# A change to a kernel

A Trainium2 kernel in Tile. Each change is traced through the code before it is run; then its result is given, and at the end why.

## The inputs

From the reference program:

~~~python
D_MODEL = 1024
BATCH = 1
SEQ = 256
DEPTH = 2
N_A = DEPTH // 2
N_B = DEPTH - N_A
MEM_LEN = 256
MEM_HEADS = 4
MEM_DH = D_MODEL // (2 * MEM_HEADS)
MEM_WIDTH = MEM_HEADS * MEM_DH
GLA_HEADS = 4
GLA_DV = D_MODEL // (2 * GLA_HEADS)
GLA_DK = GLA_DV // 2
GLA_QK = GLA_HEADS * GLA_DK
GLA_V = GLA_HEADS * GLA_DV
GLA_RANK = 16
GLA_TAU = 16.0
GLA_CHUNK = 64
NSA_HEADS = 8
NSA_GROUPS = 2
NSA_HPG = NSA_HEADS // NSA_GROUPS
NSA_DH = D_MODEL // (2 * NSA_HEADS)
NSA_WIDTH = NSA_HEADS * NSA_DH
KV_WIDTH = NSA_GROUPS * NSA_DH
CMP_BLOCK = 32
CMP_STRIDE = 16
CMP_HIDDEN = 256
SEL_BLOCK = 64
SEL_TOPN = 16
WINDOW = 512
Q_BLOCK = 128
FFN_DIM = ((8 * D_MODEL // 3 + 127) // 128) * 128
CONV_WIDTH = 3
EPS = 1e-6
A_PROJ = 2 * GLA_QK + 2 * GLA_V + GLA_RANK + MEM_WIDTH
B_PROJ = NSA_WIDTH + 3 * NSA_HEADS + MEM_WIDTH
SHARED_KV_PROJ = 6 * KV_WIDTH
F32 = jnp.float32
DEPTH_2 = 1
CHUNK = 64
N_META = 16
D_MIX = D_MODEL
D_ATTN = D_MIX // 2
HEAD_DIM = 64
D_POOL = D_MIX - D_ATTN
def setup_inputs(seed=0):
    out = dict(first_inputs(seed))
    for name, value in second_inputs(seed + 1).items():
        if name != "x":
            out[name + "_2"] = value
    return out
def setup_inputs(seed=0):
    import zlib
    import numpy as np
    out = dict(_drawn_inputs(seed))
    spreads = {}
    factors = {'g_mem': 8.0,
     'conv_b': 7.468,
     'a_b_alpha': 8.0,
     'a_g_head': 5.127,
     'g_kv': 8.0,
     'pe_k': 8.0,
     'pe_v': 2.681,
     'q_norm_w_2': 6.156,
     'k_norm_w_2': 8.0}
    for name, (base, spread) in spreads.items():
        noise = np.random.default_rng([zlib.crc32(name.encode()), seed]).standard_normal(out[name].shape)
        drawn = base * np.exp(spread * noise) if base else spread * noise
        out[name] = __import__('jax').numpy.asarray(drawn.astype(out[name].dtype))
    for name, factor in factors.items():
        out[name] = (out[name] * factor).astype(out[name].dtype)
    return out
~~~

## The kernel

This version passes the check below. Parts that the changes do not touch are left out, as marked.

~~~python
import numpy as np
import concourse.bass as bass
import concourse.tile as tile
from concourse import mybir
FT = mybir.dt.float32
FR = mybir.dt.float32r
I32 = mybir.dt.int32
U8 = mybir.dt.uint8
AF = mybir.ActivationFunctionType
OP = mybir.AluOpType
AX = mybir.AxisListType
PSUM = bass.MemoryType.PSUM
D, T, KD, META, LT, FF, NF = 1024, 256, 8, 16, 272, 2816, 22
# ... lines 14 to 23 stand in the diff
    return _blk(name, l, [(c0, 128)])
def _half(name, l, c0):
    return [_blk(name, l, [(c0, 512)])]
def _down(name, l, m):
# ... lines 28 to 35 left out
def _consts():
    c = {}
    i = np.arange(128)
    c["ident"] = np.eye(128, dtype=np.float32)
    c["ones"] = np.ones((128, 128), np.float32)
    c["blk"] = (i[:, None] // 64 == i[None, :] // 64).astype(np.float32)
    c["msuf"] = (i[:, None] > i[None, :]).astype(np.float32)
    lv, mk = [], []
    for s in (64, 32, 16, 8, 4, 2, 1):
        j, t = i[:, None], i[None, :]
        same = j // (2 * s) == t // (2 * s)
        second = (t % (2 * s)) >= s
        mid = (t // (2 * s)) * 2 * s + s
        lv.append((same & np.where(second, (j >= mid) & (j <= t), (j > t) & (j < mid))).astype(np.float32))
        mk.append((same & (j < mid)).astype(np.float32)[:, np.flatnonzero(second[0])])
    mk.append(np.eye(128, dtype=np.float32))
    c["mlev"] = np.concatenate(lv, 1)
    c["mpre"] = (i[:, None] <= i[None, :]).astype(np.float32)
    c["gmask"] = np.concatenate(mk, 1)
    t, s = i[:, None] + 128, np.arange(256)[None, :]
    c["dist"] = np.where(t >= s, t - s, 3.0e38).astype(np.float32)
    bc = []
    for tt in range(2):
        t = i[:, None, None, None] + 128 * tt
        j, g, n = np.arange(4)[None, :, None, None], np.arange(2)[None, None, :, None], np.arange(16)[None, None, None, :]
        d = t - (16 * n + 31)
        slope = 2.0 ** -(4.0 * g + j + 1.0)
        bc.append(np.where((d >= 0) & (n < 15), -slope * d, NEG).astype(np.float32).reshape(128, 128))
    c["distc"] = np.concatenate(bc, 1)
    c["hmask"] = (i[:, None] // 16 == np.arange(8)[None, :]).astype(np.float32)
    r = np.zeros((128, 128), np.float32)
# ... lines 67 to 70 left out
    c["four"] = (i[:, None] % 32 == np.arange(32)[None, :]).astype(np.float32)
    r = np.zeros((128, 128), np.float32)
    r[:16] = np.tile(np.eye(16, dtype=np.float32), (1, 8))
# ... lines 74 to 76 left out
GCONST = {k: CONST.pop(k) for k in ("msuf", "mlev", "mpre", "gmask")}
GMASK = GCONST.pop("gmask")
COFF, _o = {}, 0
for _k, _v in CONST.items():
    COFF[_k] = (_o, _v.shape[1])
    _o += _v.shape[1]
NCONST = _o
VOFF, _o = {}, 0
for _k, _n in (("g_mix0", 8), ("g_mix1", 8), ("g_ffn0", 8), ("g_ffn1", 8), ("g_mem0", 8), ("g_mem1", 8), ("g_kv", 8),
               ("g_final", 8), ("norm1", 8), ("norm2", 8), ("conv_w0", 66), ("conv_w1", 66), ("conv_b0", 22),
               ("conv_b1", 22), ("g_head", 1), ("qn", 1), ("kn", 1), ("pool_scale", 4), ("b_fg", 1), ("pe_k", 16),
               ("pe_v", 16)):
    VOFF[_k] = (_o, _n)
    _o += _n
NVEC = _o
class Ev:
    def __init__(self):
        self.t = None
class Slots:
    def __init__(self, tiles):
        self.free = [(0.0, i, t) for i, t in enumerate(tiles)]
        self.n = len(tiles)
class Op:
    def __init__(self, eng, dur, fn, lat=0.0, table=None):
        self.eng, self.dur, self.fn, self.lat, self.table = eng, dur, fn, lat, table
class Thread:
    def __init__(self, gen, prio, t, n):
        self.gen, self.prio, self.t, self.n, self.item, self.eng, self.done = gen, prio, t, n, None, None, Ev()
LNEXP, EXPTANH, SILU = "natural_log_exp_and_others", "exp_and_others", "silu_and_others"
TABLES = {"Exp": (LNEXP, EXPTANH), "Ln": (LNEXP,), "Silu": (SILU,), "Tanh": (EXPTANH,)}
LOAD, TICK = 1.3, 3.4
HOP = {"P": 0.2, "V": 0.13, "S": 0.17, "G": 0.17, "D": 0.1}
class Sched:
    def __init__(self, nc):
        self.nc, self.exp_set = nc, LNEXP
        self.at = dict.fromkeys("PVSGD", 0.0)
        self.threads, self.now, self.hop, self.n, self.table, self.busy = [], 0.0, 0.0, 0, None, {}
    def spawn(self, gen, prio=5):
        th = Thread(gen, prio, self.now + self.hop, self.n)
        self.n += 1
        self.threads.append(th)
        self.threads.sort(key=lambda x: (x.prio, x.n))
        self._advance(th, None)
        return th.done
    def set(self, ev):
        ev.t = self.now + self.hop
    def give(self, slots, tile):
        slots.free.append((self.now + self.hop, self.n, tile))
        self.n += 1
    def _advance(self, th, value):
        keep = self.now, self.hop
# ... lines 128 to 135 stand in the diff
            self.threads.remove(th)
        self.now, self.hop = keep
    def _settle(self):
        moved = True
        while moved:
            moved = False
            for th in list(self.threads):
                it = th.item
                if it is None or isinstance(it, Op):
                    continue
                if isinstance(it, Slots):
                    if it.free:
                        best = min(it.free, key=lambda f: f[:2])
                        it.free.remove(best)
                        if best[0] > th.t:
                            th.t, th.eng = best[0], None
# ... lines 152 to 154 left out
                evs = [it] if isinstance(it, Ev) else it
                if all(e.t is not None for e in evs):
                    last = max([e.t for e in evs], default=0.0)
                    if last > th.t:
                        th.t, th.eng = last, None
                    self._advance(th, None)
                    moved = True
    def tables(self, name):
        self.table = name
        self.nc.scalar.preload_act_table_set(name)
        self.at["S"] += LOAD
    def array(self, start, dur, share):
        tick = int(start / TICK)
        if self.busy.get(tick - 1, 0.0) < 0.37 * TICK:
            dur *= 2
        left = dur
        while left > 0:
            n = min(left, (tick + 1) * TICK - start)
            self.busy[tick] = self.busy.get(tick, 0.0) + n * share
            left, start, tick = left - n, start + n, tick + 1
        return dur
    def run(self):
        while True:
            self._settle()
            best = None
            for th in self.threads:
                it = th.item
                if not isinstance(it, Op):
                    continue
                hop = 0.0 if th.eng is None or it.eng == th.eng in "PD" else HOP[th.eng]
                start = max(self.at[it.eng], th.t + hop)
                cost = start + (LOAD if it.table and self.table not in TABLES[it.table] else 0.0)
                if best is None or cost < best[0] - 1e-9:
                    best = (cost, start, th)
            if best is None:
                assert not self.threads, [(t.prio, t.gen.__name__, type(t.item)) for t in self.threads]
                return max(self.at.values())
            cost, start, th = best
# ... lines 193 to 199 stand in the diff
            th.t, th.eng = cost + dur + it.lat, it.eng
            self._advance(th, None)
def _n(ap):
    n = 1
    for s in ap.shape[1:]:
        n *= s
    return n
class Eng:
    def __init__(self, name, eng):
        self.name, self.eng = name, eng
    def __getattr__(self, op):
        f = getattr(self.eng, op)
        def make(out, *a, **k):
            n = _n(out)
            table = None
            if self.name == "S":
                if op == "activation":
                    func = str(a[1]).split(".")[-1]
# ... lines 218 to 221 left out
            elif self.name == "V":
                if op == "tensor_reduce":
                    n = _n(a[0])
# ... lines 225 to 232 left out
            return Op(self.name, d, lambda: f(out, *a, **k), table=table)
# ... lines 234 to 236 left out
        self.ev, self.uses, self.hi, self.lo = Ev(), 0, None, None
# ... lines 238 to 256 left out
def _chunks(plan):
    out, n, size = [], 0, 0
    for i, b in enumerate(plan):
        m = sum(c for _, c in b[2])
        for k in range(b[3], b[4]):
            if n + m > size or n // PIECE != (n + m - 1) // PIECE:
                size, n = (256, PIECE, CHUNK)[min(len(out), 2)], 0
                out.append([0, []])
            out[-1][1].append((i, k, n, m))
# ... lines 266 to 278 left out
class Weights:
    def __init__(self, sch, plan, dram, dma, V, S, raw, hi, lo):
        self.sch, self.plan, self.dram, self.dma, self.V, self.S = sch, plan, dram, dma, V, S
        self.raw, self.hi, self.lo = raw, hi, lo
        self.chunks, tiles = [], [[] for _ in plan]
        for n, ts in _chunks(plan):
            parts = [Piece() for _ in range(0, n, PIECE)]
            for i, _, o, m in ts:
                parts[o // PIECE].uses += 1
                tiles[i].append((parts[o // PIECE], o % PIECE, m))
            self.chunks.append((n, parts, Ev()))
        self.blocks = list(zip(plan, tiles))[::-1]
# ... lines 291 to 301 left out
    def _load(self, dst, src, landed):
        yield self.dma(dst, src)
        self.sch.set(landed)
    def _cuts(self):
        for c in range(len(self.chunks)):
            yield self.chunks[c][2]
            n, parts, _, raw = self.chunks[c]
# ... lines 309 to 314 left out
    def _rest(self, p, raw, o, m, left):
        p.lo = yield self.lo
        yield self.V.tensor_sub(p.lo[:, :m], raw[:, o:o + m], p.hi[:, :m].bitcast(FT))
# ... lines 318 to 321 left out
    def get(self, b):
        have, tiles = self.blocks.pop()
        assert have == b, (have, b)
        return tiles
# ... lines 326 to 330 left out
class Set:
    def __init__(self, pair, n=KD, w=T):
        self.pair, self.hi, self.lo = pair, pair[0][:, :, :w], pair[1][:, :, :w]
        self.ev = [Ev() for _ in range(n)]
def body(tc, io):
# ... lines 336 to 338 left out
    V, S, G = Eng("V", nc.vector), Eng("S", nc.scalar), Eng("G", nc.gpsimd)
    P = nc.tensor
    spawn, give = sch.spawn, sch.give
# ... lines 342 to 344 left out
    def slots(pl, n, shape, name, dt=FT):
        return Slots([pl.tile(shape, dt, name=f"{name}{i}") for i in range(n)])
    def dma(dst, src, q=None):
        n = _n(dst) * 4.0 * dst.shape[0]
        return Op("D", 0.05 + n / 370e3, lambda: (q or nc.sync).dma_start(dst, src), lat=2.0)
    def mmcost(lhsT, rhs):
        n = _n(rhs)
        if lhsT.dtype == FR:
            return 0.000425 * n if n >= 256 else 0.213
        return 0.0017 * n if n >= 128 else 0.02 + 0.0008 * _n(lhsT) + 0.0008 * n
    def pe(*calls, side=1):
        def fn():
            for o, a, b, s, e in calls:
                r = P.matmul(o, a, b, start=s, stop=e)
            return r
        cost = [mmcost(a, b) for _, a, b, _, _ in calls]
        op = Op("P", sum(cost) / side, fn)
        op.share = sum(c * a.shape[0] * _n(a) for c, (_, a, _, _, _) in zip(cost, calls)) / 16384.0 / op.dur
        op.n = len(calls)
        return op
    def tr(*calls):
        def fn():
            for o, a, b in calls:
                r = P.transpose(o, a, b)
            return r
        op = Op("P", 0.11 * len(calls), fn)
        op.share = calls[0][1].shape[0] * _n(calls[0][1]) / 16384.0
        op.n = len(calls)
        return op
    base = pool("base")
    W = Weights(sch, _plan(), io["w"], dma, V, S, slots(base, 2, [128, CHUNK], "wraw"),
                slots(base, NP, [128, PIECE], "whi", FR), slots(base, NP, [128, PIECE], "wlo", FR))
    sets = Slots([(base.tile([128, KD, LT], FR, name=f"xh{i}"), base.tile([128, KD, LT], FR, name=f"xl{i}"))
                  for i in range(2)])
    heads = (base.tile([128, KD, T], FR, name="ch"), base.tile([128, KD, T], FR, name="cl"))
    x = base.tile([128, KD, T], FT, name="x")
    mem = base.tile([128, KD, T], FT, name="mem")
    meta = base.tile([128, KD, META], FT, name="meta")
    vec = base.tile([128, NVEC], FT, name="vec")
    cst = base.tile([128, NCONST], FT, name="cst")
    sqs = slots(base, 3, [128, LT], "sqt")
    sums = slots(base, 3, [128, T], "sum")
    norms = Slots([(base.tile([128, 2], FT, name=f"nt{i}"), base.tile([128, T], FT, name=f"nb{i}")) for i in range(3)])
    tiny = slots(base, 12, [128, 32], "tiny")
    diag = slots(base, 1, [128, 2, 128], "dg")
    rb2 = base.tile([128, LT], FT, name="rb2")
    gfn = base.tile([128, KD], FT, name="gfn")
# ... lines 392 to 394 left out
    def v3(t, a, n=None):
        n = n or 512 // a
        return t[:, :a * n].rearrange("p (a b) -> p a b", a=a)
    def C(name):
        o, n = COFF[name]
        return cst[:, o:o + n]
    def vcol(name, i=0):
        o, n = VOFF[name]
        return vec[:, o + i:o + i + 1]
    def vcols(name):
# ... lines 405 to 414 stand in the diff
            for i, (p, o, m) in enumerate(W.get(b)):
                kk = b[3] + i
                yield p.ev, st.ev[kk]
                wh, wl = p.hi[:, o:o + m], p.lo[:, o:o + m]
# ... lines 419 to 422 left out
    def mm3_tok(pss, blocks, st):
        n, k = sum(b[4] - b[3] for b in blocks), 0
        for b in blocks:
            for i, (p, o, m) in enumerate(W.get(b)):
# ... lines 427 to 443 left out
    def proj(b, st, nm, out, ev, scale=None, n=T, rb=None):
        bank = yield acc
        ps = bank[:sum(c for _, c in b[2]), :n]
        yield from mm3(ps, [b], st)
        p = out.shape[0]
        def th():
            yield nm.ev
            r = (nm.rb if rb is None else rb)[:p, :]
            if scale is None:
# ... lines 453 to 458 left out
    def proj_tok(blocks, st, nm, outs, ev):
        bk = []
        for _ in range(2):
            b = yield acc
            bk.append(b)
        n = outs[0].shape[1]
        yield from mm3_tok([b[:, :n] for b in bk], blocks, st)
        def th():
            yield nm.ev
            for tt in range(2):
                yield S.activation(outs[tt], bk[tt][:, :n], AF.Copy, scale=nm.rt[:, tt:tt + 1])
                give(acc, bk[tt])
            sch.set(ev)
        spawn(th(), 2)
    def split(src, hi, lo):
        yield S.copy(hi, src)
        yield V.tensor_sub(lo, src, hi.bitcast(FT))
    def scaled_split(src, g, hi, lo):
        yield S.activation(hi, src, AF.Copy, scale=g)
        yield V.scalar_tensor_tensor(lo, src, g, hi.bitcast(FT), op0=OP.mult, op1=OP.subtract)
    def set_tile(src, g, st, m, after=(), cuts=((0, T, 0),)):
# ... lines 480 to 485 left out
    def rsqrt(v, y, at):
        yield V.tensor_scalar(y.bitcast(I32), v.bitcast(I32), 1, None, op0=OP.logical_shift_right)
        yield V.tensor_scalar(y.bitcast(I32), y.bitcast(I32), -1.0, 1597463007.0, op0=OP.mult, op1=OP.add)
        for _ in range(3):
            yield V.scalar_tensor_tensor(at, y, -0.5, v, op0=OP.mult, op1=OP.mult)
            yield V.tensor_mul(at, at, y)
            yield V.scalar_tensor_tensor(y, at, 1.5, y, op0=OP.add, op1=OP.mult)
# ... lines 493 to 495 left out
        def add(self, src, m, after=(), **kw):
# ... lines 497 to 515 left out
        for tt in range(2):
# ... lines 517 to 520 left out
        for tt in range(2):
# ... lines 522 to 540 left out
    def residual(m, bank, sm, outs, after=()):
# ... lines 542 to 603 left out
    def ffn(l, fs, nm, ready, after, second=False):
        with tc.tile_pool(name=f"ffn{l}", bufs=1, reuse_waits="tile") as pl:
            hid = Set((pl.tile([128, NF, T], FR, name="hh"), pl.tile([128, NF, T], FR, name="hl")), NF)
            fa, fsl, fb = slots(pl, 3, [128, T], "fa"), slots(pl, 3, [128, T], "fs"), slots(pl, 3, [128, T], "fb")
            if not second:
                padded = Slots([])
                def pads():
                    for i in range(3):
                        t = pl.tile([128, T + 2], FT, name=f"pad{i}")
                        yield G.memset(t[:, 0:2], 0.0)
                        give(padded, t)
                spawn(pads(), 1)
            def gate(i, bank, out):
                yield nm.ev
                s = yield fsl
                if second:
# ... lines 620 to 633 left out
                out.append(s)
# ... lines 635 to 645 left out
            for i in range(NF):
                names = ("w_gate_2", "w_up_2") if second else ("w_up", "w_up")
                bank, g = (yield acc), []
                yield from mm3(bank[:, :T], [_std(names[0], 0 if second else l, 128 * i)], fs)
                done = spawn(gate(i, bank, g), 2)
                bank = yield acc
                yield from mm3(bank[:, :T], [_std(names[1], 0 if second else l, (0 if second else FF) + 128 * i)], fs)
# ... lines 653 to 655 left out
            for m in range(8):
                bank = yield acc
                yield from mm3(bank[:, :T], [_down("w_down_2" if second else "w_down", 0 if second else l, m)], hid)
                if m == 7:
                    give(norms, nm.pair)
                after(m, bank)
    x_ev, mem_ev, meta_ev, early_ev, const_ev = [Ev() for _ in range(4)], Ev(), Ev(), Ev(), Ev()
    def load(ev, dst, src, prio=1):
        def th():
            yield dma(dst, src)
            sch.set(ev)
        spawn(th(), prio)
    vec_ev = Ev()
    def gains():
        yield vec_ev
        yield V.tensor_mul(gfn, vcols("g_final"), vcols("norm1"))
    def main():
        load(vec_ev, vec, io["vec"])
        W.start()
        for i in range(4):
            load(x_ev[i], x[:, 2 * i:2 * i + 2, :], io["x"][:, 2 * i:2 * i + 2, :], 1 if i < 2 else 2)
        spawn(gains(), 7)
        load(early_ev, cst[:, :256], io["cst"][:, :256], 3)
        load(const_ev, cst[:, 256:], io["cst"][:, 256:], 7)
        xs, nm = Set((yield sets)), Norm((yield norms))
        sq = yield sums
        sm = Sum(sq)
        for j in range(KD):
            set_tile(x[:, j, :], vcol("g_mix0", j), xs, j, after=(x_ev[j // 2], vec_ev))
            sm.add(x[:, j, :], j, after=(x_ev[j // 2],))
        norm_rows(nm, sm, sq)
        nm_mem = Norm((yield norms))
        heads_a = Set(heads)
        sch.exp_set = "natural_log_exp_and_others"
        with tc.tile_pool(name="gla", bufs=1, reuse_waits="tile") as pl:
            def t_(shape, name, dt=FT):
                return pl.tile(shape, dt, name=name)
            gc, gr = t_([128, 576], "gc", U8), t_([128, 1152], "gr", FR)
            wal = t_([64, 256], "wal")
            e_ = slots(pl, 2, [128, 1024], "ge")
            gc_ev, gr_ev, wal_ev = Ev(), Ev(), Ev()
            def consts():
                yield dma(wal, io["w_alpha"])
                sch.set(wal_ev)
                for a in (0, 576):
                    t = yield e_
                    yield dma(t[:, 0:576], io["gcst"][:, a:a + 576])
                    yield S.copy(gr[:, a:a + 576], t[:, 0:576])
                    give(e_, t)
                sch.set(gr_ev)
                t = yield e_
                yield dma(t[:, 0:576], io["gmask"])
                yield G.tensor_copy(gc, t[:, 0:576])
                give(e_, t)
                sch.set(gc_ev)
            spawn(consts(), 3)
            def late_loads():
                yield gr_ev
                yield dma(mem, io["mem"])
                sch.set(mem_ev)
                yield dma(meta, io["meta"])
# ... lines 717 to 723 left out
            alrT, qT, kT = t_([64, T], "alrT"), t_([128, 2, T], "gq"), t_([128, 2, T], "gk")
            a_ev, q_ev, k_ev = Ev(), [Ev(), Ev()], [Ev(), Ev()]
            yield from proj(ALR, xs, nm, alrT[0:32, :], a_ev)
            lt, la, lh, ll = t_([128, 2, 256], "lt"), t_([128, 2, 256], "la"), t_([128, 2, 256], "lh", FR), t_([128, 2, 256], "ll", FR)
            la_ev = Ev()
            def decay():
# ... lines 730 to 732 left out
                pz = v3(bank, 2)
# ... lines 734 to 743 left out
                yield from proj(_std("a_w_in", 0, 128 * f), xs, nm, qT[:, f, :], q_ev[f], 0.125)
            for f in range(2):
                yield from proj(_std("a_w_in", 0, 256 + 128 * f), xs, nm, kT[:, f, :], k_ev[f])
            at, ax = t_([128, 2, 2, 2, 128], "gat"), t_([128, 2, 2, 128], "gax")
            kx, qx = t_([128, 2, 128], "gkx"), t_([128, 2, 128], "gqx")
            qes = slots(pl, 2, [128, 7, 128], "gqe")
            at_ev, ax_ev, kx_ev = [Ev(), Ev()], Ev(), {}
            def later(a, lv):
                return a.rearrange("p f (n w) -> p f n w", n=1 << lv)[:, :, :, 64 >> lv:]
            def expo(tt, f, out):
                c = slice(tt * 128, tt * 128 + 128)
                yield la_ev, gr_ev
                et = yield e_
                e = et.rearrange("p (a b) -> p a b", a=8)
                qe = yield qes
                for half in range(2):
                    bank = yield att
                    a0 = 128 * tt + 512 * half
                    yield pe(*[(bank, w[:, tt, f * 128:f * 128 + 128], gr[:, a0:a0 + 512], i == 0, i == 1)
# ... lines 763 to 767 left out
                yield V.tensor_mul(qe, e[:, l0:l0 + 7], qT[:, f, None, c].to_broadcast([128, 7, 128]))
                ke = e[:, l0:l0 + 7]
                yield V.tensor_mul(ke, ke, kT[:, f, None, c].to_broadcast([128, 7, 128]))
                if tt == 0:
                    yield V.tensor_mul(kx[:, f, :], e[:, 0], kT[:, f, c])
                else:
                    yield V.tensor_mul(qx[:, f, :], e[:, 7], qT[:, f, c])
                kx_ev[tt, f] = Ev()
                sch.set(kx_ev[tt, f])
                out.append((et, qe, ke))
            def copy_level(tt, lv, bk, left, done):
                for e in range(2):
                    if lv < 7:
                        m = gc[:, None, 64 * lv:64 * lv + 64].to_broadcast([128, 2, 64])
                        m = m.rearrange("p f (n w) -> p f n w", n=1 << lv)
                        o, i = later(at[:, tt, e], lv), later(v3(bk[e], 2, 128), lv)
                    else:
                        o, i, m = at[:, tt, e], v3(bk[e], 2, 128), gc[:, None, 448:576].to_broadcast([128, 2, 128])
                    yield V.copy_predicated(o, m, i)
                    give(att, bk[e])
                left[0] -= 1
                if not left[0]:
                    sch.set(done)
            def levels():
                yield V.memset(at, 0.0)
                for tt in range(2):
# ... lines 794 to 798 left out
                    for lv in range(8):
                        bk = [(yield att), (yield att)]
                        calls = []
                        for f in range(2):
                            et, qe, ke = got[f][0]
                            for e in range(2):
                                r = slice(e * 64, e * 64 + 64)
                                o = bk[e][:, f * 128:f * 128 + 128]
                                if lv < 7:
                                    calls.append((o, ke[r, lv, :], qe[r, lv, :], True, True))
                                else:
                                    calls.append((o, kT[r, f, c], qT[r, f, c], True, True))
                        yield pe(*calls)
                        spawn(copy_level(tt, lv, bk, left, at_ev[tt]), 3)
# ... lines 813 to 815 left out
                bk = [(yield att), (yield att)]
                yield pe(*[(bk[e][:, f * 128:f * 128 + 128], kx[e * 64:e * 64 + 64, f, :], qx[e * 64:e * 64 + 64, f, :], True, True)
                           for f in range(2) for e in range(2)])
                for e in range(2):
                    yield V.tensor_copy(ax[:, e], v3(bk[e], 2, 128))
                    give(att, bk[e])
                sch.set(ax_ev)
            levels_done = spawn(levels(), 3)
            v, v_ev = t_([128, 2, 512], "gv"), Ev()
            yield from proj_tok(_half("a_w_in", 0, 512), xs, nm, [v[:, 0, :], v[:, 1, :]], v_ev)
            sr, r_ev = t_([128, 4, T], "sr"), [Ev() for _ in range(4)]
            for h in range(4):
                yield from proj(_std("a_w_in", 0, 1024 + 128 * h), xs, nm, sr[:, h, :], r_ev[h])
            def out_rows(tt):
# ... lines 830 to 834 left out
                po = v3(bank, 4)
                calls = []
                for h in range(4):
                    calls.append((po[:, h, :], at[:, tt, h % 2, h // 2, :], v[:, tt, h * 128:h * 128 + 128], True, tt == 0))
                    if tt == 1:
                        calls.append((po[:, h, :], ax[:, h % 2, h // 2, :], v[:, 0, h * 128:h * 128 + 128], False, True))
                yield pe(*calls)
# ... lines 842 to 846 left out
                yield V.tensor_mul(on, po, ro[:, :, None].to_broadcast([128, 4, 128]))
# ... lines 848 to 850 left out
                pt = v3(bank, 4)
# ... lines 852 to 870 left out
            mq, mq_ev = t_([128, 4, T], "mq"), [Ev() for _ in range(4)]
# ... lines 872 to 879 left out
            mk_ev, mv_ev = [Ev() for _ in range(4)], Ev()
# ... lines 881 to 889 left out
            yield [nm.ev]
        give(norms, nm.pair)
        fs, sq, nm = Set((yield sets)), (yield sums), Norm((yield norms))
        sm = Sum(sq)
# ... lines 894 to 902 stand in the diff
            b["sm"] = Sum(b["sq"])
        def after0(m, bank):
            residual(m, bank, ((b["sm"], {}),), ((b["ks"], vcol("g_kv", m), WHOLE), (b["qs"], vcol("g_mix1", m), WHOLE)))
# ... lines 906 to 914 stand in the diff
            def t_(shape, name, dt=FT):
                return pl.tile(shape, dt, name=name)
            ck2, ck2_ev = {n: t_([128, 2, 64], f"c{n}2") for n in "kv"}, Ev()
            cks = slots(pl, 2, [128, 4, 256], "ck1")
            def smalls():
                for n in "kv":
                    yield dma(ck2[n], io[f"w_c{n}2"])
# ... lines 922 to 924 left out
            sv4, mkT = t_([128, 4, T], "sv4"), t_([128, 4, T], "mkT")
            mv = sv4.rearrange("p a b -> p (a b)").rearrange("p (a b) -> p a b", a=2)
            for i, n in enumerate("kv"):
# ... lines 928 to 930 left out
                def swap(s0=s0, s1=s1, e0=e0, n=n):
                    yield e0
                    yield dma(s1[0:64, :], s0[64:128, :])
                    yield dma(s1[64:128, :], s0[0:64, :])
                    sch.set(src_ev[n])
                spawn(swap(), 3)
            kbd, vbd, hT = t_([128, 32], "kbd"), t_([128, 8, 64], "vbd"), t_([128, 4, 32], "hT")
            vc, pcT = t_([32, 64], "vc"), t_([128, T], "pcT")
            cmp_ev, pc_ev, gate_ev, gates = Ev(), Ev(), Ev(), t_([128, 2, 24], "gates")
            q, q_ev = t_([128, 4, T], "nq"), [Ev() for _ in range(4)]
# ... lines 941 to 946 left out
            def ck_load(n, a, t):
                yield dma(t, io[f"w_c{n}1"][:, 4 * a:4 * a + 4, :])
                ck_box[n, a].append(t)
                sch.set(ck_box[n, a][0])
            spawn(ck_loads(), 3)
            def compress():
                flat, hq = t_([128, 16, 32], "flat"), t_([128, 2, 256], "hq")
                yield G.memset(flat, 0.0)
                for i, n in enumerate("kv"):
                    yield src_ev[n]
                    o = VOFF[f"pe_{n}"][0]
                    for half in range(2):
                        r = slice(half * 64, half * 64 + 64)
                        for g in range(2):
                            sv = src[n][0 if g == half else 1].rearrange("q (n r b) -> q r b n", r=8, b=2)
                            for jh in range(2):
                                yield V.tensor_add(flat[r, jh * 8:jh * 8 + 8, g * 16:g * 16 + 15], sv[r, :, half, jh:jh + 15],
                                                   vec[r, o + jh * 8:o + jh * 8 + 8, None].to_broadcast([64, 8, 15]))
                    sch.set(flat_ev[i])
                    pq = yield att
                    for a in range(4):
                        yield ck_box[n, a][0]
                        ck1 = ck_box[n, a][1]
                        yield pe(*[(pq[32 * b:32 * b + 32, :256], flat[:, 4 * b + a, :], ck1[:, b, :], a == 0, a == 3) for b in range(4)], side=4)
# ... lines 971 to 976 left out
                yield S.copy(h1, v3(bank, 2)[0:32])
# ... lines 978 to 981 left out
                yield S.activation(h2, h2, AF.Tanh, scale=float(np.sqrt(2.0 / np.pi)))
                yield V.scalar_tensor_tensor(h2, h2, 1.0, h1, op0=OP.add, op1=OP.mult)
                bank = yield att
                pt = v3(bank, 4, 32)
# ... lines 986 to 1054 left out
            def chain(j, g, tt, bias, pT, out):
# ... lines 1056 to 1078 left out
                pt = v3(bank, 2 * nk, 128)
# ... lines 1080 to 1084 left out
            def heads_of(j):
# ... lines 1086 to 1089 left out
                for g in range(2):
                    b = yield biases
                    bs.append(b)
                    yield G.tensor_scalar(b, C("dist"), -2.0 ** -(4 * g + j + 1), None, op0=OP.mult)
                for tt in range(2):
                    for g in range(2):
                        got[g, tt] = yield pTs[tt]
                        evs.append(Ev())
# ... lines 1098 to 1104 left out
                for tt in range(2):
                    nk, c = tt + 1, slice(tt * 128, tt * 128 + 128)
                    calls = [(po[g * 64:g * 64 + 64, c], vbd[:, 2 * j + g, :], pcT[:, c], True, False) for g in range(2)]
                    for b in range(2):
                        for k in range(nk):
                            for g in range(2):
                                calls.append((po[g * 64:g * 64 + 64, c], vsw[:, k, b * 128 + g * 64:b * 128 + g * 64 + 64],
                                              got[g, tt][:, b * nk + k, :], False, b == 1 and k == nk - 1))
                    yield pe(*calls, side=2)
                for (_, tt), t in got.items():
# ... lines 1115 to 1121 left out
            mq, mq_ev = t_([128, 4, T], "mq"), [Ev() for _ in range(4)]
# ... lines 1123 to 1128 left out
            mk_ev, mv_ev = [Ev() for _ in range(4)], Ev()
# ... lines 1130 to 1137 left out
        give(norms, nm.pair)
        give(norms, nm_mem.pair)
        fs, sq, nm = Set((yield sets)), (yield sums), Norm((yield norms))
        sm = Sum(sq)
# ... lines 1142 to 1150 stand in the diff
            c["s4"], c["shh"] = Sum(c["sq4"]), Sum(c["sqh"])
            spawn(meta_rows(c["hs"]), 4)
        def meta_rows(hs):
            msq = yield tiny
            t = yield tiny
            for j in range(KD):
                yield S.activation(t[:, :META] if j else msq[:, :META], meta[:, j, :], AF.Square)
                if j:
                    yield V.tensor_add(msq[:, :META], msq[:, :META], t[:, :META])
                yield from scaled_split(meta[:, j, :], vcol("norm1", j), hs.hi[:, j, 128:144], hs.lo[:, j, 128:144])
# ... lines 1161 to 1169 left out
            give(tiny, t)
            sch.set(rm_ev)
        def after1(m, bank):
            residual(m, bank, ((c["s4"], {}), (c["shh"], {"scale": vcol("g_final", m)})),
# ... lines 1174 to 1183 stand in the diff
        def both_norms():
            yield s4.ev[KD - 1]
            a, b = (yield tiny), (yield tiny)
            yield from mean_tok(sq4, a[:, 0:2])
            give(sums, sq4)
            yield from rsqrt(a[:, 0:2], nm4.rt, a[:, 2:4])
            yield shh.ev[KD - 1]
# ... lines 1191 to 1205 left out
        def hidden():
            yield from bcast_tok(nm4.rt, (nm4.rb[:, 0:128], nm4.rb[:, 128:256]))
            yield hs.ev
            for m in range(KD):
                yield V.scalar_tensor_tensor(x[:, m, :], x[:, m, :], vcol("g_final", m), nm4.rb, op0=OP.mult, op1=OP.mult)
# ... lines 1211 to 1219 stand in the diff
            def t_(shape, name, dt=FT):
                return pl.tile(shape, dt, name=name)
            sel, wpool, sel_ev, wp_ev = t_([8, 1024], "sel"), t_([128, 4, 128], "wpool"), Ev(), Ev()
            load(sel_ev, sel, io["sel"], 5)
            load(wp_ev, wpool, io["w_pool"], 5)
            coef, coef_ev = t_([128, 2], "coef"), Ev()
            q, k = t_([128, 4, T], "fq"), t_([128, 4, LT], "fk")
# ... lines 1227 to 1232 left out
            def head_norm(buf, n, cf, ev, out):
# ... lines 1234 to 1249 left out
                for sl, t in zip(hn, (mt, yt, zt)):
                    give(sl, t)
                sch.set(out)
            f1, f2, cum, one8 = t_([8, LT], "f1"), t_([8, LT], "f2"), t_([8, LT], "cum"), t_([8, LT], "one8")
            cumt, f_ev, cum_ev = t_([128, 2, 8], "cumt"), Ev(), Ev()
            def forget():
# ... lines 1256 to 1267 left out
                pt = v3(bank, 2, 8)
# ... lines 1269 to 1273 left out
            biases = Slots([(pl.tile([128, 144], FT, name=f"fbias0_{i}"), pl.tile([128, LT], FT, name=f"fbias1_{i}")) for i in range(3)])
            p_ = slots(pl, 4, [128, LT], "fp")
            pms, pmT, pm_ev = [t_([128, 8, 16], f"pm{tt}") for tt in range(2)], t_([128, T], "pmT"), Ev()
            pT = {(h, tt): t_([128, tt + 1, 128], f"fpT{h}_{tt}") for h in range(8) for tt in range(2)}
            qn_ev, kn_ev = [Ev() for _ in range(4)], [Ev() for _ in range(4)]
            p_ev = {(h, tt): Ev() for h in range(8) for tt in range(2)}
            def head(h):
# ... lines 1281 to 1285 left out
                yield pe((bank[:, :LT], sel[:, h * 128:h * 128 + 128], cum, True, True))
                ends = []
                for tt in range(2):
# ... lines 1289 to 1291 left out
                    ends.append(Ev())
# ... lines 1293 to 1296 left out
            def chain(h, tt, n, b, end):
                j, r, d0 = h // 2, slice((h % 2) * 64, (h % 2) * 64 + 64), 144 * tt
                yield G.affine_select(b[:, d0:d0 + 128], b[:, d0:d0 + 128], pattern=[[-1, 128]], compare_op=OP.is_ge,
# ... lines 1300 to 1349 left out
            def pooling(g, bank):
# ... lines 1351 to 1356 left out
                for i in range(g + 1):
                    d, o = 1 << i, (1 << (i + 1)) - 1
                    s2 = yield ss
                    yield G.tensor_add(s2[:, o:], s[:, o:], s[:, o - d:LT - d])
                    if s is not u:
# ... lines 1362 to 1378 left out
            v, vm, vmb = t_([128, 2, 512], "fv"), t_([16, 512], "fvm"), t_([128, 8, 64], "vmb")
            vts, v_ev, vm_ev = slots(pl, 2, [128, LT], "vt"), [Ev() for _ in range(4)], Ev()
            def values(j, vt, ev):
                yield ev
                bank = yield att
                pv = v3(bank, 3, 128)
# ... lines 1385 to 1390 left out
            def meta_values():
# ... lines 1392 to 1394 left out
                yield V.tensor_mul(vmb, v3(bank, 8), C("hmask")[:, :, None].to_broadcast([128, 8, 64]))
# ... lines 1396 to 1404 left out
            def mix(j):
# ... lines 1406 to 1409 left out
                calls = []
                for tt in range(2):
                    c = slice(tt * 128, tt * 128 + 128)
                    for i in range(tt + 2):
                        for e in range(2):
                            h = 2 * j + e
                            o = po[e * 64:e * 64 + 64, c]
                            if i <= tt:
                                calls.append((o, v[:, i, h * 64:h * 64 + 64], pT[h, tt][:, i, :], i == 0, False))
                            else:
                                calls.append((o, vmb[:, h, :], pmT[:, c], False, True))
                yield pe(*calls, side=2)
# ... lines 1422 to 1427 left out
            def first(m, bank):
                part[m] = residual(m, bank, (), (), (h_ev,))
            yield from out_half("w_out_2", 4, heads_c, first)
            yield heads_c.ev
        fs, sq, nm = Set((yield sets)), (yield sums), Norm((yield norms))
        sm = Sum(sq)
# ... lines 1434 to 1442 stand in the diff
                yield V.tensor_add(y[:, :T], bank[:, :T], x[:, m, :])
                give(acc, bank)
                yield dma(io["out"][m], y[:, :T], )
                give(sqs, y)
            spawn(th(), 1)
        yield from ffn(2, fs, nm, tuple, last, second=True)
    with tc.manual_schedule():
        sch.tables(LNEXP)
        spawn(main(), 9)
# ... lines 1452 to 1458 stand in the diff
def _layout(inputs, plan):
    a = {k: np.asarray(v) for k, v in inputs.items()}
    def src(b):
        w = a[b[0]]
        return w if b[1] is None else w[b[1]]
    bo = a["b_w_out"]
    a["b_w_out"] = np.concatenate([bo[:, 0:512].reshape(-1, 2, 4, 64, D).transpose(0, 2, 1, 3, 4).reshape(-1, 512, D),
                                   bo[:, 512:]], 1)
    w = np.zeros(NW, np.float32)
    o = 0
    for n, tiles in _chunks(plan):
        view = w[o:o + 128 * n].reshape(128, n)
        for i, k, p, _ in tiles:
# ... lines 1472 to 1480 left out
    vec = np.zeros((128, NVEC), np.float32)
    def put(name, v):
        o, n = VOFF[name]
        vec[:v.shape[0], o:o + n] = v
# ... lines 1485 to 1491 left out
    put("g_final", cols(a["g_final"]))
    put("norm1", cols(a["norm1_w_2"][0]))
    put("norm2", cols(a["norm2_w_2"][0]))
    put("g_head", cols(a["a_g_head"][0]))
    put("qn", np.concatenate([a["q_norm_w_2"][0]] * 2)[:, None])
    put("kn", np.concatenate([a["k_norm_w_2"][0]] * 2)[:, None])
# ... lines 1498 to 1501 left out
    wal = np.zeros((64, 256), np.float32)
    wal[0:16] = a["a_w_alpha"][0]
    wal[32] = a["a_b_alpha"][0]
    sel = np.zeros((8, 8, 128), np.float32)
    for h in range(8):
        sel[h, h] = -1.0
    def feat(v):
        return np.ascontiguousarray(v.T.reshape(KD, 128, -1).transpose(1, 0, 2))
    def ktiles(v):
        return np.ascontiguousarray(v.reshape(-1, 128, v.shape[1]).transpose(1, 0, 2))
    def quarters(v):
        return np.ascontiguousarray(v.reshape(4, 4, 128, 256).transpose(2, 1, 0, 3).reshape(128, 16, 256))
    return {
        "w": w, "x": feat(a["x"][0]), "mem": feat(a["mem"][0]), "meta": feat(a["meta_tokens_2"]), "vec": vec,
        "cst": np.concatenate(list(CONST.values()), 1), "gcst": np.concatenate(list(GCONST.values()), 1), "gmask": GMASK,
        "sel": sel.reshape(8, 1024), "w_alpha": wal,
        "w_ck1": quarters(a["w_ck1"]), "w_cv1": quarters(a["w_cv1"]), "w_ck2": ktiles(a["w_ck2"]),
        "w_cv2": ktiles(a["w_cv2"]), "w_pool": np.ascontiguousarray(a["w_pool_2"][0].transpose(1, 0, 2)),
    }
SHAPES = {"w": (NW,), "x": (128, KD, T), "mem": (128, KD, T), "meta": (128, KD, META), "vec": (128, NVEC),
          "cst": (128, NCONST), "gcst": (128, 1152), "gmask": (128, 576), "sel": (8, 1024), "w_alpha": (64, 256), "w_ck1": (128, 16, 256),
          "w_cv1": (128, 16, 256), "w_ck2": (128, 2, 64), "w_cv2": (128, 2, 64), "w_pool": (128, 4, 128)}
def build():
    import concourse.bacc as bacc
# ... lines 1526 to 1532 stand in the diff
    from concourse.bass_utils import run_bass_kernel_spmd
    nc, plan = build()
    arrays = _layout(inputs, plan)
    r = run_bass_kernel_spmd(nc, [{f"in_{n}_dram": v for n, v in arrays.items()}], core_ids=[0])
    out = r.results[0]["out_0_dram"]
    return np.ascontiguousarray(out.reshape(D, T).T).reshape(1, T, D)
~~~

## The check

Each version is built for the chip and then run in the instruction-level simulator with its race detector on. The run must end, and the outputs must be finite and agree with the reference within bounds. A version can fail by a data race, a semaphore race, a deadlock, NaN or inf, wrong values, a read of memory that it has not written, or a refusal by the build. The simulator fills memory that was never written with NaN and refuses most reads of bytes that still belong to an earlier tile. Tile gives a tile its slot at its first write; tiles of one tag take their slots in the order in which the code first writes them, while other ready work may be reordered; a deadlock over slots is found when the kernel is built.

## Change 1, to the kernel above

~~~diff
--- before.py
+++ after.py
@@ -14,10 +14,7 @@
 EPS = 1e-6
 NEG = -3.0e38
 CHUNK, PIECE, NW = 2048, 1024, 37322752
-DEBUG = False
 NP = 4
-TC = {}
-LOG = None
 def _blk(name, l, cols, k0=0, k1=8):
     return (name, l, tuple(cols), k0, k1)
 def _std(name, l, c0):
@@ -128,8 +125,6 @@
         self.now, self.hop = th.t, HOP.get(th.eng, 0.0)
         try:
             th.item = th.gen.send(value)
-            if LOG is not None and isinstance(th.item, Slots): th.why = "slot " + str(th.item.free[0][2] if th.item.free else th.item.n)[:40]
-            elif LOG is not None and not isinstance(th.item, Op): th.why = "ev"
         except StopIteration:
             th.item = None
             th.done.t = th.t
@@ -193,7 +188,6 @@
             it = th.item
             if it.table and self.table not in TABLES[it.table]:
                 self.tables(self.exp_set if it.table == "Exp" else TABLES[it.table][0])
-            if LOG is not None: old = self.at[it.eng]; r = it.fn(); LOG.append((it.eng, old, cost, it.dur, th.gen.__name__, getattr(th, "why", ""), th.gen.gi_frame.f_lineno, th.gen.gi_yieldfrom.gi_frame.f_lineno if th.gen.gi_yieldfrom is not None else 0, th.prio, getattr(it, 'n', 1), getattr(getattr(r, 'ins', r), 'name', None), id(th)))
             else: it.fn()
             dur = it.dur if it.eng != "P" else self.array(cost, it.dur, it.share)
             self.at[it.eng] = cost + dur
@@ -405,10 +399,6 @@
         o, n = VOFF[name]
         return vec[:, o:o + n]
     ident, ones = C("ident"), C("ones")
-    def dbg(name, ap):
-        if DEBUG:
-            d = nc.dram_tensor("dbg_" + name, tuple(ap.shape), FT, kind="ExternalOutput").ap()
-            nc.gpsimd.dma_start(d, ap)
     def mm3(ps, blocks, st, cols=lambda a: a):
         n, k = sum(b[4] - b[3] for b in blocks), 0
         for b in blocks:
@@ -894,9 +884,6 @@
         yield from out_half("a_w_out", 4, heads_a, lambda m, bank: residual(
             m, bank, ((sm, {}),), ((fs, vcol("g_ffn0", m), WHOLE),), (part[m],)))
         norm_rows(nm, sm, sq)
-        if DEBUG:
-            yield sm.ev
-            dbg("x_mix0", x)
         b = {}
         def ready0():
             b["ks"], b["qs"], b["nm"], b["sq"] = Set((yield sets)), Set((yield sets)), Norm((yield norms)), (yield sums)
@@ -906,9 +893,6 @@
         yield from ffn(0, fs, nm, ready0, after0)
         ks, qs, nm = b["ks"], b["qs"], b["nm"]
         norm_rows(nm, b["sm"], b["sq"])
-        if DEBUG:
-            yield b["sm"].ev
-            dbg("x_ffn0", x)
         sch.exp_set = "exp_and_others"
         heads_b = Set(heads)
         with tc.tile_pool(name="nsa", bufs=1, reuse_waits="tile") as pl:
@@ -1142,9 +1126,6 @@
         yield from out_half("b_w_out", 4, heads_b, lambda m, bank: residual(
             m, bank, ((sm, {}),), ((fs, vcol("g_ffn1", m), WHOLE),), (part[m],)))
         norm_rows(nm, sm, sq)
-        if DEBUG:
-            yield sm.ev
-            dbg("x_mix1", x)
         rm_ev, c = Ev(), {}
         def ready1():
             c["hs"], c["sq4"], c["sqh"] = Set((yield sets), w=LT), (yield sums), (yield sums)
@@ -1174,10 +1155,6 @@
                      ((c["hs"], gfn[:, m:m + 1], ((0, 128, 0), (128, 128, 144))),))
         yield from ffn(1, fs, nm, ready1, after1)
         hs, sq4, sqh, s4, shh = c["hs"], c["sq4"], c["sqh"], c["s4"], c["shh"]
-        if DEBUG:
-            yield s4.ev
-            yield shh.ev
-            dbg("x_ffn1", x)
         nm2, nm4 = Norm(), Norm((yield norms))
         nm2.rb = rb2
         h_ev = Ev()
@@ -1211,9 +1188,6 @@
             give(norms, nm4.pair)
             sch.set(h_ev)
         spawn(both_norms(), 1)
-        if DEBUG:
-            yield h_ev
-            dbg("h", x)
         sch.exp_set = "natural_log_exp_and_others"
         heads_c = Set(heads)
         with tc.tile_pool(name="fox", bufs=1, reuse_waits="tile") as pl:
@@ -1434,9 +1408,6 @@
         yield from out_half("w_out_2", 0, heads_c, lambda m, bank: residual(
             m, bank, ((sm, {}),), ((fs, vcol("norm2", m), WHOLE),), (part[m],)))
         norm_rows(nm, sm, sq)
-        if DEBUG:
-            yield sm.ev
-            dbg("h_mix", x)
         def last(m, bank):
             def th():
                 y = yield sqs
@@ -1452,7 +1423,6 @@
         end = sch.run()
     assert not W.blocks
     ctx.close()
-    print("scheduled", end)
     return W.plan, end
 def strided(a):
     return bass.AP(tensor=a.tensor, offset=a.offset, ap=[list(a.ap[0]), [144, 2], [1, 128]])
@@ -1526,7 +1496,7 @@
     nc = bacc.Bacc("TRN2", target_bir_lowering=False, num_devices=1)
     io = {n: nc.dram_tensor(f"in_{n}_dram", s, FT, kind="ExternalInput").ap() for n, s in SHAPES.items()}
     io["out"] = nc.dram_tensor("out_0_dram", (KD, 128, T), FT, kind="ExternalOutput").ap()
-    with tile.TileContext(nc, **TC) as tc:
+    with tile.TileContext(nc) as tc:
         plan, _ = body(tc, io)
     return nc, plan
 def kernel(**inputs):
~~~

### Trace

1. The hunks, in the diff's order.
- Hunk 1 removes the module names `DEBUG = False`, `TC = {}` and `LOG = None`. `NP = 4` stays.
- Hunk 2, in `Sched._advance`, removes the `if LOG is not None and isinstance(th.item, Slots)` line and its `elif`, which set `th.why`.
- Hunk 3, in `Sched.run`, removes the line `if LOG is not None: old = ...; r = it.fn(); LOG.append(...)`. The line `else: it.fn()` after it stays as context.
- Hunk 4 removes the helper `dbg`, with its `dram_tensor` and `nc.gpsimd.dma_start`.
- Hunks 5 to 10 remove six `if DEBUG:` blocks, each with one or two `yield` waits (`sm.ev`, `b["sm"].ev`, `s4.ev`, `shh.ev`, `h_ev`) and a `dbg(...)` call on `x`.
- Hunk 11 removes `print("scheduled", end)`.
- Hunk 12 changes `tile.TileContext(nc, **TC)` to `tile.TileContext(nc)`.
- No pool, tag, shape, PSUM bank or semaphore is named anew.

2. Hunks 1, 2, 11 and 12. With `LOG = None`, both conditions in `_advance` were false, so `th.why` was never set, and its only printed reader was the removed `LOG.append`. `**TC` with `TC = {}` passed no argument, so the call is the same. The print emitted no instruction. No printed line still uses `DEBUG`, `TC`, `LOG` or `dbg`; the left-out lines are not shown.

3. Hunks 4 to 10. Do the removed `yield` waits take any ordering with them? Each stood under `if DEBUG:` with `DEBUG = False`, so `yield sm.ev`, `yield b["sm"].ev`, `yield s4.ev`, `yield shh.ev` and `yield h_ev` never ran, and `dbg` was never called. `main` stays a generator through its other yields. The order of thread events is untouched by these seven hunks.

4. Hunk 3. Before the change the tail of `run` held two separate statements:
- `if it.table and self.table not in TABLES[it.table]:` followed by `self.tables(...)`;
- `if LOG is not None: ...` followed by `else: it.fn()`.
With `LOG` None the `else` always ran, so every op was emitted. After the change, `else: it.fn()` has the same indentation as `if it.table and ...` and follows its body directly. Is this a syntax error? No: the `else` is legal and now binds to the table test. An op is emitted only when that test is false. When it is true, `self.tables(...)` emits `preload_act_table_set`, `it.fn()` is skipped, and `self._advance(th, None)` moves the thread on as if the op had been issued.

5. Which ops meet the true branch? `TABLES` holds `Exp`: (LNEXP, EXPTANH), `Ln`: (LNEXP,), `Silu`: (SILU,), `Tanh`: (EXPTANH,). The lines of `Eng.make` that assign `table` from `func` (218 to 221) are left out; the printed `Op(..., table=table)` passes it on, and the keys are activation names. By hand:
- Start: `sch.tables(LNEXP)` sets `self.table` to LNEXP.
- An `Exp` or `Ln` under LNEXP: the test is false and the op is emitted.
- The first `Silu` under LNEXP: LNEXP is not in (SILU,), so the table is switched and the activation is dropped. Later `Silu` ops are emitted.
- An `Exp` or `Ln` after a `Silu`: SILU is in neither tuple, so it is dropped as well.
- `S.activation(h2, h2, AF.Tanh, ...)` in `compress`: dropped unless EXPTANH is already active.
Every table switch therefore loses exactly one activation. Costs and durations are computed as before, so the schedule and the set of switches are those of the passing version.

6. Does the build refuse or deadlock? The dropped instruction's `Ev` and `give` calls still happen in the Python scheduler, so no thread stalls and `assert not self.threads` holds. The semaphores come from the dependencies of the emitted instructions, so a dropped op leaves no wait without its increment. One op fewer needs no more space. Whether the builder rejects a read of a tile with no writer is not shown by any printed line, so nothing is rested on it.

7. What does a dropped activation leave behind? There are at least two cases.
- In place, such as `S.activation(h2, h2, AF.Tanh, ...)`: the bytes are written and finite. The next line, `V.scalar_tensor_tensor(h2, h2, 1.0, h1, op0=OP.add, op1=OP.mult)`, uses the unscaled argument of tanh instead of tanh. That gives wrong values.
- Out of place, into a tile that has no earlier writer: the consumer reads bytes never written under that name.

8. The first switch. During the `gla` pool `self.table` starts as LNEXP and `sch.exp_set` is LNEXP, so the decay and `expo` exponentials need no switch until a `Silu` appears. `sr` is written in full by `proj(_std("a_w_in", 0, 1024 + 128 * h), xs, nm, sr[:, h, :], r_ev[h])` for h = 0 to 3. Any activation applied to it lies in left-out lines (830 to 870), so its function and destination cannot be quoted. If an in-place op on `sr` is dropped, the run goes on with finite wrong values.

9. The FFN gate. `ffn(0, ...)` opens a new pool, with `fsl = slots(pl, 3, [128, T], "fs")` giving fresh tiles `fs0`, `fs1`, `fs2` of 256 fp32 per partition. `gate` takes `s = yield fsl` and ends with `out.append(s)`. The activation between these lines (620 to 633) is left out. For i = 0, `s` is `fs0`, which has no writer outside `gate`. If the gate's activation is the op that writes `s` and the table is not SILU at that point, `fs0` is read unwritten, over bytes that the closed `gla` pool held. That is a read of another tile's data. The same question returns in `ffn(1)`, after `nsa` ran with `exp_set = "exp_and_others"` and a `Tanh`, and in `ffn(2)`, after `fox` was set to LNEXP. In those two the table is not SILU on entry once an `Exp` or `Tanh` has run in between.

10. The return switches. On entry to `nsa` and `fox`, the first `Exp`, `Ln` or `Tanh` after the FFN is also dropped. Their likely destinations include fresh tiles such as `f1`, `f2` and the `fp` slots, in new pools over reused bytes. Those lines are left out, but they add further places for a read with no writer.

11. Weighing. Eleven hunks remove dead code. Hunk 3 rebinds `else: it.fn()` and drops one activation at each table switch on every schedule, so a pass is very unlikely. Wrong values are only found when the outputs are compared at the end. A read of a fresh slot in a new pool stops the simulator during the run, and there are several switches at the start of new pools, the `fs0` slot of `gate` foremost. A NaN from never-used bytes is the second possibility, and finite wrong values from in-place drops alone the third. The forecast is a read of memory that was never written or still holds an earlier tile's data.

Verdict before the run: it reads memory that it has not written, or goes out of bounds (chance of passing: 2 in 100).

### Result

The version read memory that it had not written, or went out of bounds.

~~~text
RuntimeError: Attempt to read data for sbuf tensor tiny4_95 (id: 43) accessed memory that's uninitialized
~~~

## Trying a fix

Step 4 found it: without the `if LOG is not None` line, `else: it.fn()` binds to the table test, so the op that calls for a table switch is never issued. `tiny4_95`, a tile of the `tiny` slots, was read in bytes that nothing had written; their likely writer is such a dropped activation, in a left-out line.

~~~diff
--- before.py
+++ after.py
@@ -189,5 +189,5 @@
             if it.table and self.table not in TABLES[it.table]:
                 self.tables(self.exp_set if it.table == "Exp" else TABLES[it.table][0])
-            else: it.fn()
+            it.fn()
             dur = it.dur if it.eng != "P" else self.array(cost, it.dur, it.share)
             self.at[it.eng] = cost + dur
~~~

With `it.fn()` unconditional, every op is issued once, after `self.tables(...)` where a switch is due, just as the passing version did with `LOG` None. Costs, order, slots and space stay as they were. The other hunks remove only branches that never ran, an empty `**TC` and a print. The remaining risk is a left-out line that still names `LOG`, `DEBUG`, `TC` or `dbg`, which is small because the failing build already ran through. Chance of passing: 97 in 100.

The patched version passed the check.

The run confirms that issuing the op after the table test cures the fault in the simulator; the patched version was not run on a chip. It adds no ordering and gives up nothing of the clean-up. The try guessed that the tile's writer stands in a left-out line, and a pass does not name that instruction. The other hunks passed only together with this one, so no run proves them singly.

## Why change 1 failed

An `else` belongs to the `if` before it at the same indentation. This follows from Python and the printed lines of `run`: once its own `if` is deleted, the `else` lets an op be emitted only when no table switch is due. `self._advance(th, None)` still resumes the thread, so the consumer is emitted without its producer.

Before the change, `LOG = None` sent every op through the `else`, whether or not a table load came first.

A chip would be harmed too: the instruction is absent from the program, so its consumer would compute on whatever SBUF held.

The trace in hindsight. Step 4 decided it: the `else` "now binds to the table test". Step 5 drew the right consequence, one lost activation per switch made in `run`.

Step 11 misplaced the read: "a fresh slot in a new pool", "the `fs0` slot of `gate` foremost". The message names a tile of the long-lived `base` pool, reported as uninitialized rather than as another tile's data.

Steps 8, 9 and 10 looked to left-out lines and named `sr`, `fs0`, `f1`, `f2` and `fp` as candidates; none considered `tiny`.

The result answers the opening question of step 6 for this kernel, as the build did not refuse. It also settles the ranking of step 11: the unwritten read came before any NaN or wrong values were reported.

To carry over. When a cleanup deletes an `if` line that served logging or debugging, check whether an `else` or `elif` stays behind and which `if` it now binds to. In a scheduler loop that emits instructions, confirm that the emitting call still runs on every path that moves a thread past its op.
